# Start-up ordering of the memory-KV projection, padded x transposes, and the low-rank gate projection moved to four column tiles

A Trainium2 kernel in Tile, reviewed for correctness before it was run.

## The reference

~~~python
import math
import jax, jax.numpy as jnp
from jax import lax
import numpy as np
D_MODEL = 2048
BATCH = 1
SEQ = 256
DEPTH = 1
DEC_BATCH = 1
DEC_SEQ = 32
PAST_LEN = 128
CHUNK = 64
Q_BLOCK = 128
N_MEM = 256
EPS = 1e-6
NEG_INF = -1e30
GLA_HEADS = 4
GLA_DK = 128
GLA_DV = 256
GLA_GATE_RANK = 16
GLA_GATE_NORM = 16.0
DIFF_HEADS = 4
DIFF_DH = 64
DIFF_DV = 128
MEM_HEADS = 4
MEM_DH = 128
REL_BUCKETS = 32
REL_MAX_DIST = 128
D_FF = 5504
GLA_QK = GLA_HEADS * GLA_DK
GLA_V = GLA_HEADS * GLA_DV
DIFF_QK = DIFF_HEADS * 2 * DIFF_DH
DIFF_V = DIFF_HEADS * DIFF_DV
MEM_W = MEM_HEADS * MEM_DH
MIX_WIDTH = GLA_V + DIFF_V + MEM_W
SPLITS = (GLA_QK, GLA_QK, GLA_V, GLA_V, GLA_GATE_RANK, DIFF_QK, DIFF_QK, DIFF_V, MEM_W)
IN_WIDTH = GLA_QK * 2 + GLA_V * 2 + GLA_GATE_RANK + DIFF_QK * 2 + DIFF_V + MEM_W
kernel_name = 'hybrid_gla_diffattn_memory_macaron_step'
def rmsnorm(x, g):
    xf = x.astype(jnp.float32)
    y = xf * lax.rsqrt(jnp.mean(xf * xf, axis=-1, keepdims=True) + EPS)
    return (y * g.astype(jnp.float32)).astype(x.dtype)
def swiglu(x, w_in, w_out):
    gate, up = jnp.split(x @ w_in, 2, axis=-1)
    return (jax.nn.silu(gate) * up) @ w_out
def rel_bucket(rel):
    nb = REL_BUCKETS // 2
    max_exact = nb // 2
    ret = jnp.where(rel > 0, nb, 0)
    n = jnp.abs(rel)
    nf = jnp.maximum(n, 1).astype(jnp.float32)
    large = max_exact + (jnp.log(nf / max_exact) / math.log(REL_MAX_DIST / max_exact)
                         * (nb - max_exact)).astype(jnp.int32)
    large = jnp.minimum(large, nb - 1)
    return ret + jnp.where(n < max_exact, n, large)
def rel_bias(q_pos, k_pos, table):
    b = rel_bucket(k_pos[None, :] - q_pos[:, None])
    return jnp.transpose(table.astype(jnp.float32)[b], (2, 0, 1))
def project_groups(h, lp):
    B, T, _ = h.shape
    idx = np.cumsum(np.array(SPLITS))[:-1].tolist()
    gq, gk, gv, gr, glr, dq, dk, dv, mq = jnp.split(h @ lp['w_in'], idx, axis=-1)
    f32 = jnp.float32
    gq = gq.reshape(B, T, GLA_HEADS, GLA_DK).astype(f32) * (GLA_DK ** -0.5)
    gk = gk.reshape(B, T, GLA_HEADS, GLA_DK).astype(f32)
    gv = gv.reshape(B, T, GLA_HEADS, GLA_DV).astype(f32)
    gg = jax.nn.log_sigmoid((glr @ lp['w_gla_g2'] + lp['b_gla_g']).astype(f32)) / GLA_GATE_NORM
    gg = gg.reshape(B, T, GLA_HEADS, GLA_DK)
    dq = rmsnorm(dq.reshape(B, T, DIFF_HEADS, 2, DIFF_DH), lp['diff_q_norm'])
    dk = rmsnorm(dk.reshape(B, T, DIFF_HEADS, 2, DIFF_DH), lp['diff_k_norm'])
    dv = dv.reshape(B, T, DIFF_HEADS, DIFF_DV)
    mq = rmsnorm(mq.reshape(B, T, MEM_HEADS, MEM_DH), lp['mem_q_norm'])
    return gq, gk, gv, gr, gg, dq, dk, dv, mq
def gla_chunk(s0, q, k, v, g):
    b = jnp.cumsum(g, axis=2)
    qe = q * jnp.exp(b)
    ke = k * jnp.exp(-b)
    C = q.shape[2]
    causal = jnp.tril(jnp.ones((C, C), dtype=bool))
    a = jnp.where(causal, jnp.einsum('bhid,bhjd->bhij', qe, ke), 0.0)
    o = jnp.einsum('bhcd,bhde->bhce', qe, s0) + jnp.einsum('bhij,bhje->bhie', a, v)
    b_last = b[:, :, -1:, :]
    s1 = jnp.exp(b_last[:, :, 0, :, None]) * s0 + jnp.einsum('bhjd,bhje->bhde', k * jnp.exp(b_last - b), v)
    return s1, o
def diff_lambda_value(lam_params, layer):
    l = lam_params.astype(jnp.float32)
    lam_init = 0.8 - 0.6 * math.exp(-0.3 * layer)
    lam = jnp.exp(jnp.sum(l[0] * l[1])) - jnp.exp(jnp.sum(l[2] * l[3])) + lam_init
    return lam, lam_init
def diff_attend(q, k, v, q_pos, k_pos, lam, table):
    s = jnp.einsum('bqhcd,bkhcd->bhcqk', q.astype(jnp.float32), k.astype(jnp.float32)) * (DIFF_DH ** -0.5)
    s = s + rel_bias(q_pos, k_pos, table)[None, :, None]
    visible = (k_pos[None, :] // CHUNK) <= (q_pos[:, None] // CHUNK)
    p = jax.nn.softmax(jnp.where(visible, s, NEG_INF), axis=-1)
    a = p[:, :, 0] - lam * p[:, :, 1]
    return jnp.einsum('bhqk,bkhd->bqhd', a, v.astype(jnp.float32))
def mem_kv(mem, lp):
    B, M, _ = mem.shape
    k, v = jnp.split(rmsnorm(mem, lp['mem_norm']) @ lp['w_mem_kv'], 2, axis=-1)
    k = rmsnorm(k.reshape(B, M, MEM_HEADS, MEM_DH), lp['mem_k_norm'])
    return k, v.reshape(B, M, MEM_HEADS, MEM_DH)
def mem_attend(q, k, v):
    s = jnp.einsum('bqhd,bmhd->bhqm', q.astype(jnp.float32), k.astype(jnp.float32)) * (MEM_DH ** -0.5)
    p = jax.nn.softmax(s, axis=-1)
    return jnp.einsum('bhqm,bmhd->bqhd', p, v.astype(jnp.float32))
def merge(gla_o, gla_r, diff_o, mem_o, lam_init, lp, dtype):
    B, T = gla_o.shape[:2]
    g = rmsnorm(gla_o, lp['gla_out_norm']) * jax.nn.silu(gla_r.reshape(B, T, GLA_HEADS, GLA_DV).astype(jnp.float32))
    d = rmsnorm(diff_o, lp['diff_out_norm']) * (1.0 - lam_init)
    cat = jnp.concatenate([g.reshape(B, T, GLA_V), d.reshape(B, T, DIFF_V), mem_o.reshape(B, T, MEM_W)], axis=-1)
    return cat.astype(dtype) @ lp['w_o']
def mix_prompt(h, mem, lp, table, layer):
    B, S, _ = h.shape
    gq, gk, gv, gr, gg, dq, dk, dv, mq = project_groups(h, lp)
    n = S // CHUNK
    def to_chunks(t):
        return t.reshape(B, n, CHUNK, t.shape[2], t.shape[3]).transpose(1, 0, 3, 2, 4)
    s0 = jnp.zeros((B, GLA_HEADS, GLA_DK, GLA_DV), jnp.float32)
    gla_state, oc = lax.scan(lambda st, xs: gla_chunk(st, xs[0], xs[1], xs[2], xs[3]), s0,
                             (to_chunks(gq), to_chunks(gk), to_chunks(gv), to_chunks(gg)))
    gla_o = oc.transpose(1, 0, 3, 2, 4).reshape(B, S, GLA_HEADS, GLA_DV)
    lam, lam_init = diff_lambda_value(lp['diff_lambda'], layer)
    nb = S // Q_BLOCK
    k_pos = jnp.arange(S)
    q_blocks = dq.reshape(B, nb, Q_BLOCK, DIFF_HEADS, 2, DIFF_DH).swapaxes(0, 1)
    pos_blocks = k_pos.reshape(nb, Q_BLOCK)
    ob = lax.map(lambda xs: diff_attend(xs[0], dk, dv, xs[1], k_pos, lam, table), (q_blocks, pos_blocks))
    diff_o = ob.swapaxes(0, 1).reshape(B, S, DIFF_HEADS, DIFF_DV)
    mk, mv = mem_kv(mem, lp)
    mem_o = mem_attend(mq, mk, mv)
    y = merge(gla_o, gr, diff_o, mem_o, lam_init, lp, h.dtype)
    return y, (dk.reshape(B, S, DIFF_HEADS, 2 * DIFF_DH), dv, gla_state, mk, mv)
def mix_sample(h, past_k, past_v, gla_s0, mem_k, mem_v, lp, table, layer):
    B, T, _ = h.shape
    P = past_k.shape[1]
    gq, gk, gv, gr, gg, dq, dk, dv, mq = project_groups(h, lp)
    gla_state, o = gla_chunk(gla_s0.astype(jnp.float32), gq.transpose(0, 2, 1, 3), gk.transpose(0, 2, 1, 3),
                             gv.transpose(0, 2, 1, 3), gg.transpose(0, 2, 1, 3))
    gla_o = o.transpose(0, 2, 1, 3)
    lam, lam_init = diff_lambda_value(lp['diff_lambda'], layer)
    k_all = jnp.concatenate([past_k.reshape(B, P, DIFF_HEADS, 2, DIFF_DH).astype(dk.dtype), dk], axis=1)
    v_all = jnp.concatenate([past_v.astype(dv.dtype), dv], axis=1)
    q_pos = P + jnp.arange(T)
    k_pos = jnp.arange(P + T)
    diff_o = diff_attend(dq, k_all, v_all, q_pos, k_pos, lam, table)
    mem_o = mem_attend(mq, mem_k, mem_v)
    y = merge(gla_o, gr, diff_o, mem_o, lam_init, lp, h.dtype)
    return y, (dk.reshape(B, T, DIFF_HEADS, 2 * DIFF_DH), dv, gla_state)
def conformer_layer(x, mix, lp):
    x = x + 0.5 * swiglu(rmsnorm(x, lp['norm_ffn1']), lp['w_ffn1_in'], lp['w_ffn1_out'])
    y, state = mix(rmsnorm(x, lp['norm_mix']))
    x = x + y
    x = x + 0.5 * swiglu(rmsnorm(x, lp['norm_ffn2']), lp['w_ffn2_in'], lp['w_ffn2_out'])
    return rmsnorm(x, lp['norm_final']), state
def setup_inputs(seed: int = 0) -> dict:
    key = jax.random.key(seed)
    ks = list(jax.random.split(key, 32))
    f32 = jnp.float32
    def nrm(shape, scale):
        return jax.random.normal(ks.pop(), shape, f32) * scale
    def gain(shape):
        return 1.0 + nrm(shape, 0.02)
    D, L = D_MODEL, DEPTH
    return {
        'x_prompt': nrm((BATCH, SEQ, D), 1.0),
        'x_sample': nrm((DEC_BATCH, DEC_SEQ, D), 1.0),
        'mem_prompt': nrm((BATCH, N_MEM, D), 1.0),
        'cache_diff_k': nrm((L, DEC_BATCH, PAST_LEN, DIFF_HEADS, 2 * DIFF_DH), 1.0),
        'cache_diff_v': nrm((L, DEC_BATCH, PAST_LEN, DIFF_HEADS, DIFF_DV), 1.0),
        'state_gla': nrm((L, DEC_BATCH, GLA_HEADS, GLA_DK, GLA_DV), 0.5),
        'cache_mem_k': nrm((L, DEC_BATCH, N_MEM, MEM_HEADS, MEM_DH), 1.0),
        'cache_mem_v': nrm((L, DEC_BATCH, N_MEM, MEM_HEADS, MEM_DH), 1.0),
        'rel_bias_table': nrm((REL_BUCKETS, DIFF_HEADS), 0.5),
        'norm_ffn1': gain((L, D)),
        'w_ffn1_in': nrm((L, D, 2 * D_FF), D ** -0.5),
        'w_ffn1_out': nrm((L, D_FF, D), D_FF ** -0.5),
        'norm_mix': gain((L, D)),
        'w_in': nrm((L, D, IN_WIDTH), D ** -0.5),
        'w_gla_g2': nrm((L, GLA_GATE_RANK, GLA_QK), GLA_GATE_RANK ** -0.5),
        'b_gla_g': nrm((L, GLA_QK), 0.1),
        'gla_out_norm': gain((L, GLA_DV)),
        'diff_q_norm': gain((L, DIFF_DH)),
        'diff_k_norm': gain((L, DIFF_DH)),
        'diff_lambda': nrm((L, 4, DIFF_DH), 0.1),
        'diff_out_norm': gain((L, DIFF_DV)),
        'mem_norm': gain((L, D)),
        'w_mem_kv': nrm((L, D, 2 * MEM_W), D ** -0.5),
        'mem_q_norm': gain((L, MEM_DH)),
        'mem_k_norm': gain((L, MEM_DH)),
        'w_o': nrm((L, MIX_WIDTH, D), MIX_WIDTH ** -0.5),
        'norm_ffn2': gain((L, D)),
        'w_ffn2_in': nrm((L, D, 2 * D_FF), D ** -0.5),
        'w_ffn2_out': nrm((L, D_FF, D), D_FF ** -0.5),
        'norm_final': gain((L, D)),
    }
def reference(x_prompt, x_sample, mem_prompt, cache_diff_k, cache_diff_v, state_gla, cache_mem_k, cache_mem_v,
              rel_bias_table, norm_ffn1, w_ffn1_in, w_ffn1_out, norm_mix, w_in, w_gla_g2, b_gla_g, gla_out_norm,
              diff_q_norm, diff_k_norm, diff_lambda, diff_out_norm, mem_norm, w_mem_kv, mem_q_norm, mem_k_norm,
              w_o, norm_ffn2, w_ffn2_in, w_ffn2_out, norm_final):
    yp, ys = x_prompt, x_sample
    pk, pv, pg, pmk, pmv, sk, sv, sg = [], [], [], [], [], [], [], []
    for l in range(DEPTH):
        lp = {
            'norm_ffn1': norm_ffn1[l], 'w_ffn1_in': w_ffn1_in[l], 'w_ffn1_out': w_ffn1_out[l],
            'norm_mix': norm_mix[l], 'w_in': w_in[l], 'w_gla_g2': w_gla_g2[l], 'b_gla_g': b_gla_g[l],
            'gla_out_norm': gla_out_norm[l], 'diff_q_norm': diff_q_norm[l], 'diff_k_norm': diff_k_norm[l],
            'diff_lambda': diff_lambda[l], 'diff_out_norm': diff_out_norm[l], 'mem_norm': mem_norm[l],
            'w_mem_kv': w_mem_kv[l], 'mem_q_norm': mem_q_norm[l], 'mem_k_norm': mem_k_norm[l], 'w_o': w_o[l],
            'norm_ffn2': norm_ffn2[l], 'w_ffn2_in': w_ffn2_in[l], 'w_ffn2_out': w_ffn2_out[l],
            'norm_final': norm_final[l],
        }
        yp, (dk_p, dv_p, g_p, mk_p, mv_p) = conformer_layer(
            yp, lambda h: mix_prompt(h, mem_prompt, lp, rel_bias_table, l), lp)
        ys, (dk_s, dv_s, g_s) = conformer_layer(
            ys, lambda h: mix_sample(h, cache_diff_k[l], cache_diff_v[l], state_gla[l], cache_mem_k[l],
                                     cache_mem_v[l], lp, rel_bias_table, l), lp)
        pk.append(dk_p); pv.append(dv_p); pg.append(g_p); pmk.append(mk_p); pmv.append(mv_p)
        sk.append(dk_s); sv.append(dv_s); sg.append(g_s)
    return (yp, ys, jnp.stack(pk), jnp.stack(pv), jnp.stack(pg), jnp.stack(pmk), jnp.stack(pmv),
            jnp.stack(sk), jnp.stack(sv), jnp.stack(sg))
_first_inputs = setup_inputs
def setup_inputs(seed=0):
    import zlib
    import numpy as np
    out = dict(_first_inputs(seed))
    spreads = {}
    factors = {'norm_ffn1': 4.902,
     'gla_out_norm': 51.148,
     'diff_q_norm': 8.0,
     'diff_k_norm': 2.814,
     'diff_out_norm': 46.325,
     'mem_norm': 8.213,
     'mem_q_norm': 27.716,
     'mem_k_norm': 7.113,
     'norm_ffn2': 7.839,
     'norm_final': 7.594,
     'cache_diff_k': 3.55,
     'cache_diff_v': 7.324}
    for name, (base, spread) in spreads.items():
        noise = np.random.default_rng([zlib.crc32(name.encode()), seed]).standard_normal(out[name].shape)
        drawn = base * np.exp(spread * noise) if base else spread * noise
        out[name] = __import__('jax').numpy.asarray(drawn.astype(out[name].dtype))
    for name, factor in factors.items():
        out[name] = (out[name] * factor).astype(out[name].dtype)
    return out
_narrow_inputs = setup_inputs
def setup_inputs(seed=0):
    out = dict(_narrow_inputs(seed))
    wider = {'cache_mem_k': 3.49,
     'cache_mem_v': 3.45,
     'gla_out_norm': 3.98,
     'diff_out_norm': 4.06,
     'norm_ffn2': 3.69,
     'norm_final': 3.12}
    for name, times in wider.items():
        mean = out[name].mean()
        out[name] = (mean + times * (out[name] - mean)).astype(out[name].dtype)
    return out
_drawn_inputs = setup_inputs
def setup_inputs(seed=0):
    import zlib
    import numpy as np
    out = dict(_drawn_inputs(seed))
    spreads = {}
    factors = {}
    for name, (base, spread) in spreads.items():
        noise = np.random.default_rng([zlib.crc32(name.encode()), seed]).standard_normal(out[name].shape)
        drawn = base * np.exp(spread * noise) if base else spread * noise
        out[name] = __import__('jax').numpy.asarray(drawn.astype(out[name].dtype))
    for name, factor in factors.items():
        out[name] = (out[name] * factor).astype(out[name].dtype)
    return out
~~~

## The kernel before

This version passed the check below.

Parts that the change does not touch are left out, as marked.

~~~python
import math
from collections import deque
from contextlib import ExitStack
import concourse.bass as bass
import concourse.tile as tile
from concourse import mybir
from concourse.masks import make_identity
from concourse._compat import with_exitstack
F32 = mybir.dt.float32
F32R = mybir.dt.float32r
I32 = mybir.dt.int32
AF = mybir.ActivationFunctionType
ALU = mybir.AluOpType
AX = mybir.AxisListType
PSUM = bass.MemoryType.PSUM
DRAM = bass.MemoryType.DRAM
P = 128
NT = 288
NS = 320
D = 2048
KB = 16
NF = 43
EPS = 1e-6
NEG = -1e30
LAM0 = 0.8 - 0.6 * math.exp(-0.0)
TT = ((0, 128), (128, 128), (256, 32))
ACT_SET = "natural_log_exp_and_others"
C_GQ, C_GK, C_GV, C_GR, C_GLR, C_DQ, C_DK, C_DV, C_MQ = 0, 512, 1024, 2048, 3072, 3088, 3600, 4112, 4624
G_MEM, G_F1, G_MQ, G_MIX, G_F2, G_FIN, G_BG, G_GO, G_DO, G_DQ, G_N = 0, 16, 32, 33, 49, 65, 81, 85, 87, 88, 89
AHEAD = 3
# ... lines 31 to 39 left out
):
    nc = tc.nc
    pe, dve, act, sp = nc.tensor, nc.vector, nc.scalar, nc.sync
    def pool(name, bufs=1, **kw):
        return ctx.enter_context(tc.tile_pool(name=name, bufs=bufs, **kw))
    const = pool("const")
    wsp = pool("wsp", 3)
    wrp = pool("wrp", 4)
    c4p = pool("c4p", 6)
    sqp = pool("sqp", 2)
    smp = pool("smp", 14)
    psm = pool("psm", 2, space=PSUM)
    ps1 = pool("ps1", 2, space=PSUM)
    ps2 = pool("ps2", 1, space=PSUM)
    dram = pool("dram", 1, space=DRAM)
    def c4(name):
        return c4p.tile([P, 1024], F32, tag="c4", name=name)
    def s1(name):
        return ps1.tile([P, 512], F32, tag="s1", name=name)
    def s2(name):
        return ps2.tile([P, 2, 512], F32, tag="s2", name=name)
    def sm(name):
        return smp.tile([P, 32], F32, tag="sm", name=name)
    def sq2(name):
        return sqp.tile([P, 2, NT], F32, tag="sq", name=name)
    def mm(out, lhsT, rhs, start=True, stop=True):
        pe.matmul(out, lhsT, rhs, start=start, stop=stop)
    def tr(out, in_):
        k = in_.shape[0]
        pe.transpose(out, in_, ident[:k, :k])
    def tt(out, a, b, op):
        dve.tensor_tensor(out, a, b, op=op)
    def mul(out, a, b):
        dve.tensor_tensor(out, a, b, op=ALU.mult)
    def ts(out, a, s):
        dve.tensor_scalar(out, a, s, None, op0=ALU.mult)
    def stt(out, a, s, b, op0, op1):
        dve.scalar_tensor_tensor(out, a, s, b, op0=op0, op1=op1)
    def split(hi, lo, src):
        act.copy(hi, src)
        tt(lo, src, hi.bitcast(F32), ALU.subtract)
    def gscale(out, src, g):
        act.activation(out, src, AF.Copy, scale=g)
    def gsplit(hi, lo, src, g):
        gscale(hi, src, g)
        stt(lo, src, g, hi.bitcast(F32), ALU.mult, ALU.subtract)
    def exp_tables():
        act.preload_act_table_set(ACT_SET)
    chunks = []
    def add_group(w, r0, nks, cols, nc_):
        for nk in nks:
            chunks.append((w, r0, nk, cols, nc_))
            r0 += nk * P
    HALVES = ((0, 22), (22, 43))
    def kparts(n):
        return [4] * (n // 4) + ([n % 4] if n % 4 else [])
    def add_ffn(wi, wo):
        F = NF * P
# ... lines 98 to 103 left out
                    f += 2
                else:
                    add_group(wi, 0, [4] * 4, [f * P, F + f * P], 128)
                    f += 1
            for g in range(8):
                add_group(wo, a * P, kparts(b - a), [g * 256], 256)
    MIX = [(k, c, g) for k, c, n in (("dq", C_DQ, 2), ("dk", C_DK, 2), ("mq", C_MQ, 2), ("dv", C_DV, 2),
                                     ("gr", C_GR, 4), ("glr", C_GLR, 1), ("gk", C_GK, 2), ("gq", C_GQ, 2),
                                     ("gv", C_GV, 4)) for g in range(n)]
    for g in range(2):
        add_group(w_mem_kv[0], 0, [2] * 8, [g * 512], 512)
    add_ffn(w_ffn1_in[0], w_ffn1_out[0])
    for kind, c0, g in MIX:
        if kind == "glr":
            add_group(w_in[0], 0, [16], [c0], 16)
        else:
            add_group(w_in[0], 0, [4] * 4, [c0 + g * 256], 256)
    for r0 in (1024, 0):
        for g in range(8):
            add_group(w_o[0], r0, [4] * 2, [g * 256], 256)
    add_ffn(w_ffn2_in[0], w_ffn2_out[0])
    staged, halved = {}, {}
    nxt = [0, 0, 0]
    def load_chunk(i):
        w, r0, nk, cols, nc_ = chunks[i]
        t = wsp.tile([P, 1024], F32, tag="ws", name=f"ws{i}")
        n = nc_ * len(cols)
        v = t[:, :nk * n].rearrange("p (k c) -> p k c", c=n)
        for j, c0 in enumerate(cols):
            sp.dma_start(v[:, :, j * nc_:(j + 1) * nc_],
                         w[r0:r0 + nk * P, c0:c0 + nc_].rearrange("(k p) c -> p k c", p=P))
        staged[i] = t
    def split_chunk(i):
        w, r0, nk, cols, nc_ = chunks[i]
        n = nc_ * len(cols)
        t = staged.pop(i)
        wh = wrp.tile([P, 1024], F32R, tag="wh", name=f"wh{i}")
        wl = wrp.tile([P, 1024], F32R, tag="wl", name=f"wl{i}")
        split(wh[:, :n * nk], wl[:, :n * nk], t[:, :n * nk])
        halved[i] = tuple(a[:, :nk * n].rearrange("p (k c) -> p k c", c=n) for a in (wh, wl))
    def loads_to(i):
        while nxt[0] <= min(i, len(chunks) - 1):
            load_chunk(nxt[0])
            nxt[0] += 1
    def splits_to(i):
        while nxt[1] <= min(i, len(chunks) - 1):
            split_chunk(nxt[1])
            nxt[1] += 1
    def consume():
        i = nxt[2]
        nxt[2] += 1
        a = AHEAD if i >= 6 else 2
        splits_to(i + a)
        loads_to(i + a + 3)
        return chunks[i][2], halved.pop(i)
    class Thread:
        def __init__(self, lag):
            self.q, self.lag, self.ready = deque(), lag, 0
        def add(self, fn, mark=None, lag=None, delay=1, after=None):
            if not self.q:
                self.ready = max(self.ready, nxt[2] + delay)
            self.q.append((fn, mark, self.lag if lag is None else lag, after))
        def can(self):
            return self.q and self.ready <= nxt[2] and (self.q[0][3] is None or self.q[0][3] in done)
        def step(self):
            fn, mark, lag, after = self.q.popleft()
# ... lines 170 to 175 left out
        def pipe(self, steps, n, mark=None, lags=None):
            rounds = n + max(age for st in steps for _, age in st)
            for r in range(rounds):
                for k, st in enumerate(steps):
                    todo = [(fn, r - age) for fn, age in st if 0 <= r - age < n]
                    if todo:
                        self.add(lambda todo=todo: [fn(i) for fn, i in todo], lag=lags[k] if lags else None)
            if mark:
                self.add(lambda: None, mark)
    done = set()
    t_main, t_mem, t_diff, t_gla = threads = [Thread(1), Thread(2), Thread(2), Thread(2)]
# ... lines 187 to 191 left out
    def need(mark):
        while mark not in done:
            t = next(t for t in threads if any(x[1] == mark for x in t.q))
            t.step()
    def gemm(nchunk, xs, nblk=2):
        ps = psm.tile([P, 2, 512], F32, tag="m", name=f"m{nxt[2]}")
        k = 0
        for ci in range(nchunk):
            nk, (wh, wl) = consume()
            for part in range(2):
                for b in range(nblk):
                    cs = slice(b * P, (b + 1) * P)
                    o = ps[:, b, :NT]
                    for j in range(nk):
                        xh, xl = xs(k + j)
                        if part == 0:
                            mm(o, wh[:, j, cs], xh, ci == 0 and j == 0, False)
                            mm(o, wh[:, j, cs], xl, False, False)
                        else:
                            mm(o, wl[:, j, cs], xh, False, ci == nchunk - 1 and j == nk - 1)
            k += nk
            if ci < nchunk - 1:
                side()
        return ps
    fstack = [None]
    def open_ffn():
        st = ExitStack()
        fstack[0] = (st, st.enter_context(tc.tile_pool(name=f"h{nxt[2]}", bufs=1)),
                     st.enter_context(tc.tile_pool(name=f"ft{nxt[2]}", bufs=1)))
    def close_ffn():
        fstack[0][0].close()
    open_ffn()
    ft = fstack[0][2]
    gmem = ft.tile([16, P], F32, name="gmem")
    sp.dma_start(gmem, mem_norm.rearrange("o (r c) -> (o r) c", c=P))
    mems = {}
    def load_mem(j, parts=1):
        t = mems[j] = c4(f"mem{j}").rearrange("p (m c) -> p m c", c=512)
        src = mem_prompt[0, :, j * 512:(j + 1) * 512].rearrange("(m p) c -> p m c", p=P)
        n = 512 // parts
        for k in range(parts):
            cs = slice(k * n, (k + 1) * n)
            sp.dma_start(t[:, :, cs], src[:, :, cs])
            if parts > 1:
                loads_to(k)
    load_mem(0, 2)
    load_mem(1)
    loads_to(2)
    xtiles = {}
    def load_x(half, t):
        t0, n = TT[t]
        a = c4(f"x{half}{t}")
        src = x_prompt[0, t0:t0 + n] if t < 2 else x_sample[0]
        sp.dma_start(a[:n, :], src[:, half * 1024:(half + 1) * 1024])
        xtiles[half, t] = a
    garow = ft.tile([17, P], F32, name="garow")
    exp_tables()
    ident = const.tile([P, P], F32, name="ident")
    make_identity(nc, ident)
    ones = const.tile([P, P], F32, name="ones")
    dve.memset(ones, 1.0)
    x_res = const.tile([P, KB, NT], F32, name="x_res")
    G = const.tile([P, G_N], F32, name="G")
    lam = const.tile([P, 1], F32, name="lam")
    uh = const.tile([P, KB, NS], F32R, name="uh")[:, :, :NT]
    ul = const.tile([P, KB, NS], F32R, name="ul")[:, :, :NT]
    acc = const.tile([P, NT], F32, name="acc")
    dkc = const.tile([P, 4, P], F32, name="dkc")
    dvc = const.tile([P, 512], F32, name="dvc")
    Bx = const.tile([P, 4, 384], F32, name="Bx")
    Bs = const.tile([P, 160], F32, name="Bs")
    mkn = ft.tile([P, P], F32, name="mkn")
    gdk = const.tile([P, 64], F32, name="gdk")
    mats = const.tile([P, 442], F32, name="mats")
    bcols, tri, smask = mats[:, 0:2], mats[:, 2:130], mats[:, 130:418]
    def gcol(i):
        return G[:, i:i + 1]
    def rsq(out, src, n, rows=P, scale=1.0, tiles=None):
        w = src.shape[1]
        v, r, t = tiles or (sm(f"rs{k}")[:rows, :w] for k in range(3))
        dve.tensor_scalar(v, src, 1.0 / n, EPS, op0=ALU.mult, op1=ALU.add)
        act.activation(r, v, AF.Ln)
        act.activation(r, r, AF.Exp, scale=-0.5)
        mul(t, v, r)
        stt(t, t, -0.5 * scale, r, ALU.mult, ALU.mult)
        stt(out, t, 1.5 * scale, r, ALU.add, ALU.mult)
    def rsq_all(out, sums, v, n, t=None):
        ps = s1("sums")
        mm(ps[:, :NT], ones, sums)
        rsq(out, ps[:, :NT], n, tiles=(v, out, sums if t is None else t))
    T3 = (0, 128, 160)
    def tok_sums(ps, block):
        for t, t0 in enumerate(T3):
            mm(ps[:, t:t + 1], block[:, t0:t0 + P], ones[:, 0:1])
    fresh = [True]
    def prep_sq(i):
        sq = sq2("sq")
        act.activation(sq, x_res[:, 2 * i:2 * i + 2, :], AF.Square)
        if fresh[0]:
            tt(acc, sq[:, 0, :], sq[:, 1, :], ALU.add)
            fresh[0] = False
        else:
            for j in range(2):
                tt(acc, acc, sq[:, j, :], ALU.add)
    def prep_u(i, g0):
        for b in (2 * i, 2 * i + 1):
            gsplit(uh[:, b, :], ul[:, b, :], x_res[:, b, :], gcol(g0 + b))
    def later_R(name):
        def f():
            w = sq2("rw")
            rsq_all(acc, acc, w[:, 0, :], float(D), w[:, 1, :])
            fresh[0] = True
        t_main.add(f, f"R_{name}")
    def Rb(n):
        return acc.unsqueeze(1).to_broadcast([P, n, NT])
    hp = fstack[0][1]
    mTh = hp.tile([P, 22, NS], F32R, tag="hh", name="mTh").rearrange("p a t -> p (a t)")[:, :4096]
    mTl = hp.tile([P, 22, NS], F32R, tag="hl", name="mTl").rearrange("p a t -> p (a t)")[:, :4096]
    mTh = mTh.rearrange("p (k m) -> p k m", m=256)
    mTl = mTl.rearrange("p (k m) -> p k m", m=256)
    mss = sm("mss")
    mrs = sm("mrs")
    pt = s1("gT")
    tr(pt[:, :16], gmem)
    act.copy(G[:, :16], pt[:, :16])
    def mem_piece(i):
        j, q = divmod(i, 2)
        for k in range(2):
            kb = 2 * i + k
            ps = s1(f"mt{kb}")[:, :256]
            for m in range(2):
                tr(ps[:, m * P:(m + 1) * P], mems[j][:, m, (2 * q + k) * P:(2 * q + k + 1) * P])
            gsplit(mTh[:, kb, :], mTl[:, kb, :], ps, gcol(G_MEM + kb))
    def mem_squares(j):
        for m in range(2):
            act.activation(mems[j][:, m, :], mems[j][:, m, :], AF.Square, accum_out=mss[:, 4 * m + j:4 * m + j + 1])
    def gains_a():
        pt = s1("gT")
        tr(pt[:, :17], garow)
        act.copy(G[:, 16:33], pt[:, :17])
    def x_step(i):
        half, o = divmod(i, 4)
        ps = s2(f"xt{i}")
        for b in range(2):
            for t, (t0, n) in enumerate(TT):
                c = (2 * o + b) * P
                tr(ps[:, b, t0:t0 + n], xtiles[half, t][:n, c:c + P])
        act.copy(x_res[:, 2 * i:2 * i + 2, :], ps[:, :, :NT])
        prep_u(i, G_F1)
        prep_sq(i)
    mkT_p, mv_p = {}, {}
    def mem_group(g):
        ps = psm.tile([P, 2, 512], F32, tag="m", name=f"mm{g}")
        if g == 0:
            mem_piece(0)
            splits_to(0)
            loads_to(3)
            load_mem(2)
            mem_piece(1)
            splits_to(1)
            loads_to(4)
        for ci in range(8):
            nk, (wh, wl) = consume()
            for part in range(2):
                for m in range(2):
                    ms = slice(m * P, (m + 1) * P)
                    for j in range(nk):
                        k = 2 * ci + j
                        if part == 0:
                            mm(ps[:, m, :], mTh[:, k, ms], wh[:, j, :], k == 0, False)
                            mm(ps[:, m, :], mTl[:, k, ms], wh[:, j, :], False, False)
                        else:
                            mm(ps[:, m, :], mTh[:, k, ms], wl[:, j, :], False, k == 15)
            if g == 0:
                if ci < 6:
                    mem_piece(ci + 2)
                if ci % 2 == 0:
                    mem_squares(ci // 2)
                if ci == 0:
                    load_mem(3)
                for c, h, t in ((1, 0, 0), (2, 0, 1), (2, 0, 2), (3, 1, 0), (5, 1, 1), (6, 1, 2)):
                    if c == ci:
                        load_x(h, t)
                if ci == 3:
                    sp.dma_start(garow[0:16, :], norm_ffn1.rearrange("o (r c) -> (o r) c", c=P))
                    sp.dma_start(garow[16:17, :], mem_q_norm)
                if ci == 6:
                    t_main.add(gains_a)
                    for i in range(8):
                        t_main.add(lambda i=i: x_step(i), f"x{i}")
            if ci < 7:
                side()
        return ps
    def view(name):
        return c4(name).rearrange("p (m c) -> p m c", c=512)
    psk = mem_group(0)
    km = ft.tile([P, 2, 512], F32, tag="km", name="km")
    ks = sm("ks")
    km8 = km.rearrange("p m (h d) -> p (m h) d", d=P)
    def km_r():
        sp.dma_start(mkn, mem_k_norm.partition_broadcast(P))
        dve.reduce_sum(mrs[:, 0:2], mss[:, 0:8].rearrange("p (m j) -> p m j", j=4), axis=AX.X)
        rsq(mrs[:, 2:4], mrs[:, 0:2], float(D))
    def km_0():
        for m in range(2):
            ts(km[:, m, :], psk[:, m, :], mrs[:, 2 + m:3 + m])
    def km_a():
        s = ft.tile([P, 2, 512], F32, tag="kq", name="kq")
        act.activation(s, km, AF.Square)
        dve.reduce_sum(ks[:, 0:8], s.rearrange("p m (h d) -> p (m h) d", d=P), axis=AX.X)
        rsq(ks[:, 8:16], ks[:, 0:8], 128.0)
    def km_b():
# ... lines 404 to 406 left out
    def km_c():
        mkT_p[0] = c4("mkT_p").rearrange("p (h m) -> p h m", m=256)
        for g in range(2):
            pv = s1(f"mkt{g}").rearrange("p (h m) -> p h m", m=256)
            for h in range(2):
                for m in range(2):
                    tr(pv[:, h, m * P:(m + 1) * P], km8[:, 4 * m + 2 * g + h, :])
            gscale(mkT_p[0][:, 2 * g:2 * g + 2, :], pv, gcol(G_MQ))
    side()
    t_mem.add(km_r, lag=3)
# ... lines 417 to 430 left out
    S = {}
    def lam_a():
        ld = S["ld"] = sq2("ld").rearrange("p a c -> p (a c)")[:, :256]
        sp.dma_start(ld, diff_lambda[0].rearrange("a d -> (a d)").unsqueeze(0).partition_broadcast(P))
        sp.dma_start(gdk, diff_k_norm.partition_broadcast(P))
        sp.dma_start(mats[:, 0:2], c_mats[:, 191:193])
        sp.dma_start(mats[:, 2:418], c_mats[:, 256:672])
    def lam_b():
        l4 = S.pop("ld").rearrange("p (a b d) -> p a b d", a=2, b=2)
        pr = sq2("pr").rearrange("p a c -> p (a c)")[:, :128].rearrange("p (a d) -> p a d", d=64)
        mul(pr, l4[:, :, 0, :], l4[:, :, 1, :])
        lt = S["lt"] = sm("lt")
        dve.reduce_sum(lt[:, 0:2], pr, axis=AX.X)
        act.activation(lt[:, 2:4], lt[:, 0:2], AF.Exp)
        stt(lam, lt[:, 2:3], LAM0, lt[:, 3:4], ALU.add, ALU.subtract)
    def gains_b():
        a = S["grow"] = c4("grow")[:, :P]
        for r, n, src in ((G_MIX, 16, norm_mix), (G_F2, 16, norm_ffn2), (G_FIN, 16, norm_final), (G_BG, 4, b_gla_g),
                          (G_GO, 2, gla_out_norm), (G_DO, 1, diff_out_norm)):
            sp.dma_start(a[r - 33:r - 33 + n, :], src.rearrange("o (r c) -> (o r) c", c=P))
        for c in range(2):
            sp.dma_start(a[G_DQ - 33:G_DQ - 32, c * 64:(c + 1) * 64], diff_q_norm)
    def gains_c():
        pt = s1("gT")
        n = G_N - 33
        tr(pt[:, :n], S.pop("grow")[:n, :])
        act.copy(G[:, 33:], pt[:, :n])
        ts(gcol(G_DO), gcol(G_DO), 1.0 - LAM0)
    def mks_a():
        S["mks"] = view("mks")
# ... lines 461 to 463 left out
    def mks_b(g):
        if g == 0:
            S["mkT_s"] = c4("mkT_s").rearrange("p (h m) -> p h m", m=256)
        pv = s1(f"mks{g}").rearrange("p (h m) -> p h m", m=256)
        for h in range(2):
            for m in range(2):
                tr(pv[:, h, m * P:(m + 1) * P], S["mks"][:, m, (2 * g + h) * P:(2 * g + h + 1) * P])
        gscale(S["mkT_s"][:, 2 * g:2 * g + 2, :], pv, gcol(G_MQ))
    def dks_a():
        S["dks"] = c4("dks")
        sp.dma_start(S["dks"][:, :512], cache_diff_k[0, 0].rearrange("p h d -> p (h d)"))
        sp.dma_start(dvc, cache_diff_v[0, 0].rearrange("p h d -> p (h d)"))
    def dks_b():
        pt_ = s1("dkst")
        for h in range(4):
            tr(pt_[:, h * P:(h + 1) * P], S["dks"][:, h * P:(h + 1) * P])
        gscale(dkc.rearrange("p h k -> p (h k)"), pt_, gcol(G_DQ))
    bias_d = dram.tile([4, 384], F32, name="bias_d")
    def bias_a():
        a = S["oh"] = c4("oh")
        sp.dma_start(a[:32, :384], c_onehot)
        sp.dma_start(a[:32, 384:388], rel_bias_table)
        sp.dma_start(a[:, 800:928], c_mats[:, 0:128])
    def bias_b():
        a = S["oh"]
        ps = s1("brow")
        mm(ps[:4, :384], a[:32, 384:388], a[:32, :384])
        act.copy(a[:4, 400:784], ps[:4, :384])
    def bias_c():
        sp.dma_start(bias_d, S["oh"][:4, 400:784])
    def bias_d_():
        a = S["hank"] = c4("hank").rearrange("p (h c) -> p h c", c=256)
        sp.dma_start(a, bass.AP(bias_d.tensor, bias_d.offset, [[1, P], [384, 4], [1, 256]]))
    def bias_e(g):
        pv = s1(f"bt{g}").rearrange("p (h c) -> p h c", c=256)
        for h in range(2):
            mm(pv[:, h, :], S["oh"][:, 800:928], S["hank"][:, 2 * g + h, :])
        act.copy(Bx[:, 2 * g:2 * g + 2, 128:384], pv)
    def bias_f():
        for h in range(4):
            sp.dma_start(Bs[32 * h:32 * h + 32, :], Bx[0:32, h, 128:288])
    def bias_g():
        dve.memset(Bx[0:64, :, 320:384], NEG)
        dve.tensor_copy(Bx[:, :, 0:128], Bx[:, :, 256:384])
    def wg2_a():
        a = c4("wg2")
        S["wg2"], S["glr"] = a[:16, :512], a[:16, 512:512 + NT]
        sp.dma_start(S["wg2"], w_gla_g2[0])
    def s0_a():
        a = S["s0"] = c4("s0_s").rearrange("p (h e) -> p h e", e=256)
        sp.dma_start(a, state_gla[0, 0].rearrange("h d e -> d h e"))
    for f in (lam_a, lam_b, gains_b, gains_c, mks_a, lambda: mks_b(0), lambda: mks_b(1), dks_a, dks_b, bias_a, bias_b, bias_c, bias_d_,
              lambda: bias_e(0), lambda: bias_e(1), bias_f, bias_g):
        t_mem.add(f, lag=4)
    t_mem.add(wg2_a)
    t_mem.add(s0_a, "prep")
    def ffn(tag, mark, g_next, final=False):
        hp, fp = fstack[0][1], fstack[0][2]
        def ft(nm, bufs):
            return fp.tile([P, 2, NT], F32, tag=nm, bufs=bufs, name=f"{nm}_{tag}")
        def u(k):
            return uh[:, k, :], ul[:, k, :]
        for half, (a, b) in enumerate(HALVES):
            hh = hp.tile([P, 22, NS], F32R, tag="hh", name=f"hh{tag}{half}")[:, :, :NT]
            hl = hp.tile([P, 22, NS], F32R, tag="hl", name=f"hl{tag}{half}")[:, :, :NT]
            f = a
            while f < b:
                pair = f + 1 < b
                n = 2 if pair else 1
# ... lines 533 to 535 left out
                sg = ft("sg", 2)[:, :n]
                mul(gs, ps[:, :n, :NT], Rb(n))
                act.activation(gs, gs, AF.Silu)
                mul(sg, gs, Rb(n))
                if pair:
                    side()
# ... lines 542 to 545 left out
                hm = ft("hm", 1)[:, :n]
                mul(hm, up, sg)
                split(hh[:, f - a:f - a + n, :], hl[:, f - a:f - a + n, :], hm)
                f += n
                if f == NF:
                    exp_tables()
                side()
            for g in range(8):
                ps = gemm(len(kparts(b - a)), lambda k: (hh[:, k, :], hl[:, k, :]))
                xs = x_res[:, 2 * g:2 * g + 2, :]
                if final and half == 1 and g == 7:
                    sq = sq2("sql")
                    last_sq.append(sq)
# ... lines 559 to 561 left out
                else:
                    stt(xs, ps[:, :, :NT], 0.5, xs, ALU.mult, ALU.add)
                if half == 1:
                    if final:
                        final_pair(g)
# ... lines 567 to 569 left out
                side()
    ffn("a", "R_ffn1", G_MIX)
    need("prep")
    close_ffn()
    mstack = ExitStack()
    t4p = mstack.enter_context(tc.tile_pool(name="t4p", bufs=8))
    mxp = mstack.enter_context(tc.tile_pool(name="mxp", bufs=1))
    tlp = mstack.enter_context(tc.tile_pool(name="tlp", bufs=2))
    ttp = mstack.enter_context(tc.tile_pool(name="ttp", bufs=3))
    def t4(name, dt=F32):
        return t4p.tile([P, 4, NT], dt, tag="t4", name=name)
    def tL(name):
        return tlp.tile([P, 768], F32, tag="tL", name=name)
    def tT(name):
        return ttp.tile([P, 512], F32, tag="tT", name=name)
    cdh = mxp.tile([P, 8, NT], F32R, name="cdh")
    cdl = mxp.tile([P, 8, NT], F32R, name="cdl")
    aTs = [mxp.tile([P, NT], F32, name=f"aT{i}") for i in range(2)]
    for a in aTs:
        dve.memset(a, 0.0)
    dec = mxp.tile([P, 4, 5], F32, name="dec")
    junk = mxp.tile([P, P], F32, name="junk")
    glr = S["glr"]
    rsm = mxp.tile([P, 9], F32, name="rsm")
    rsd = mxp.tile([P, 18], F32, name="rsd")
    osum = mxp.tile([P, 18], F32, name="osum")
    M = {}
    MS = 128 ** -0.5
# ... lines 598 to 670 left out
    DS = 64 ** -0.5
# ... lines 672 to 695 left out
    def dv_a(t):
        t0, n = TT[t]
        if t == 0:
            M["dvt"] = mxp.tile([P, 3, 512], F32, tag="tk", name="dvt")
# ... lines 700 to 706 left out
    SEG_P, SEG_S = ((0, 128), (128, 384)), ((0, 160),)
# ... lines 708 to 721 left out
    def diff_s(i):
        st = M["diff", i]
        ps = st["s"]
        L = st["L"] = tL("dL")[:, :768 if i < 4 else 320].rearrange("p (c k) -> p c k", c=2)
# ... lines 726 to 851 left out
    def gla_kdt(t):
        t0, n = TT[t]
        if t == 0:
            M["kdt"] = mxp.tile([P, 3, 512], F32, tag="tk", name="kdt")
# ... lines 856 to 859 left out
    def gla_v(h):
# ... lines 861 to 869 left out
        for b in range(2):
            tr(ps[:32, b * P:(b + 1) * P], raw[:, b, 256:288])
        act.copy(M["gvt"][2][:32, hs], ps[:32, :256])
    def gla_A(h):
        ke, qe = M["S"], M["GB"]
        ps = s1("gA")
        for t, (t0, n) in enumerate(TT):
            mm(ps[:n, t0:t0 + n], ke[:, h, t0:t0 + n], qe[:, h, t0:t0 + n])
        aT = aTs[h % 2]
        for t in range(2):
            ts_ = slice(t * P, (t + 1) * P)
            dve.copy_predicated(aT[:, ts_], tri.bitcast(I32), ps[:, ts_])
        dve.copy_predicated(aT[:32, 256:288], tri[:32, 0:32].bitcast(I32), ps[:32, 256:288])
        kdt, gvt = M["kdt"], M["gvt"]
        pk = M["gK", h] = s2("gK")
        ps_ = M["gKs", h] = s1("gKs")
        for c in range(4):
            r = slice(64 * (c % 2), 64 * (c % 2) + 64)
            mm(pk[:, c % 2, 256 * (c // 2):256 * (c // 2) + 256], kdt[r, c // 2, h * P:(h + 1) * P],
               gvt[c // 2][r, h * 256:(h + 1) * 256])
        mm(ps_[:, :256], kdt[0:32, 2, h * P:(h + 1) * P], gvt[2][0:32, h * 256:(h + 1) * 256])
        st = M["st", h] = c4("st").rearrange("p (c e) -> p c e", e=256)
        act.copy(st.rearrange("p (a b) e -> p a b e", b=2)[:, :, 0, :], pk[:, 0, :].rearrange("p (a e) -> p a e", e=256))
    def gla_B(h):
        st = M["st", h]
        po, pS = M.pop(("gK", h))[:, 1, :], M.pop(("gKs", h))
        stt(st[:, 1, :], st[:, 0, :], dec[:, h, 1:2], po[:, 0:256], ALU.mult, ALU.add)
        stt(st[:, 2, :], st[:, 1, :], dec[:, h, 2:3], st[:, 2, :], ALU.mult, ALU.add)
# ... lines 898 to 900 left out
    def gla_C(h):
        st = M.pop(("st", h))
        aT, qe, gvt, s0 = aTs[h % 2], M["GB"], M["gvt"], S["s0"]
        sp.dma_start(gla_state_prompt[0, 0, h], st[:, 3, :])
        sp.dma_start(gla_state_sample[0, 0, h], M.pop(("ss", h))[:, :256])
        ps = s2("go")
        for b in range(2):
            vs = slice(h * 256 + b * P, h * 256 + (b + 1) * P)
            es = slice(b * P, (b + 1) * P)
            mm(ps[:, b, 0:128], gvt[0][:, vs], aT[:, 0:128], True, False)
            mm(ps[:, b, 64:128], st[:, 0, es], qe[:, h, 64:128], False, True)
            mm(ps[:, b, 128:256], gvt[1][:, vs], aT[:, 128:256], True, False)
            mm(ps[:, b, 128:192], st[:, 1, es], qe[:, h, 128:192], False, False)
            mm(ps[:, b, 192:256], st[:, 2, es], qe[:, h, 192:256], False, True)
            mm(ps[:, b, 256:288], gvt[2][0:32, vs], aT[0:32, 256:288], True, False)
            mm(ps[:, b, 256:288], s0[:, h, es], qe[:, h, 256:288], False, True)
        if h % 2 == 0:
            M["O", h // 2] = t4("O")
        O = M["O", h // 2][:, 2 * (h % 2):2 * (h % 2) + 2, :]
# ... lines 920 to 927 left out
    def gla_D(h):
        sq = M.pop(("gsq", h))
        O = M["O", h // 2][:, 2 * (h % 2):2 * (h % 2) + 2, :]
        r = M["gr", h] = tT("gr")[:, :NT]
        rsq_all(r, sq[:, 0, :], sq[:, 1, :], 256.0)
        mul(O, O, M["sgr"][h // 2][:, 2 * (h % 2):2 * (h % 2) + 2, :])
    def gla_E(h):
        r = M.pop(("gr", h))
        if h % 2 == 0:
            M["cat", h // 2] = (t4("gch", F32R), t4("gcl", F32R))
        for b in range(2):
            o = M["O", h // 2][:, 2 * (h % 2) + b, :]
            stt(o, o, gcol(G_GO + b), r, ALU.mult, ALU.mult)
        js = slice(2 * (h % 2), 2 * (h % 2) + 2)
        ch, cl = M["cat", h // 2]
        split(ch[:, js, :], cl[:, js, :], M["O", h // 2][:, js, :])
    later_R("mix")
    def u(k):
        return uh[:, k, :], ul[:, k, :]
    for kind, c0, g in MIX:
        if kind == "glr":
            ps = psm.tile([P, 2, 512], F32, tag="m", name="mglr")
            nk, (wh, wl) = consume()
            for j in range(nk):
                o = ps[:16, 0, :NT]
                mm(o, wh[:, j, :], uh[:, j, :], j == 0, False)
                mm(o, wh[:, j, :], ul[:, j, :], False, False)
                mm(o, wl[:, j, :], uh[:, j, :], False, j == nk - 1)
            mul(glr, ps[:16, 0, :NT], acc[:16, :])
            for f in (lambda: gla_z(0), lambda: gla_z(1), gla_g1, gla_g2):
                t_gla.add(f)
            t_gla.add(gla_g3, "E1")
            t_gla.add(gla_g4)
            side()
            continue
        ps = gemm(4, u)
        need("R_mix")
        pv = ps[:, :, :NT]
        if kind in ("mq", "dq", "dk", "dv", "gk"):
            if g == 0:
                M[kind] = t4(kind)
            mul(M[kind][:, 2 * g:2 * g + 2, :], pv, Rb(2))
        if kind == "gr":
            if g % 2 == 0:
                M.setdefault("sgr", []).append(t4("sgr"))
            raw = M["sgr"][g // 2][:, 2 * (g % 2):2 * (g % 2) + 2, :]
            mul(raw, pv, Rb(2))
        elif kind == "gk" and g == 1:
            for j in range(2):
                t_gla.add(lambda j=j: gla_k1(j))
                t_gla.add(lambda j=j: gla_k2(j), lag=1)
        elif kind == "mq" and g == 1:
            head_sums(t_mem, "mq", ones[:, 0:1], 128.0, 1, rsm, MS)
            t_mem.pipe([[(mem_a, 0), (mem_c, 2), (mem_b, 1), (mem_e, 0)], [(mem_n, 0)]], 5, "mem", lags=(1, 2))
        elif kind == "dq" and g == 1:
            head_sums(t_diff, "dq", bcols, 64.0, 2, rsd, DS)
        elif kind == "dk" and g == 1:
            t_diff.pipe([[(dk_b, 1), (dk_a, 0)]], 3)
        elif kind == "dv" and g == 1:
            for t in range(3):
                t_diff.add(lambda t=t: dv_a(t), lag=1)
            t_diff.pipe([[(diff_a, 0), (diff_c, 2), (diff_b, 1), (diff_s, 0)], [(diff_e, 0)], [(diff_n, 0)]], 5,
                        lags=(1, 1, 2))
            t_diff.add(dv_out, lag=1)
            t_diff.add(od_a)
            for k in range(3):
                t_diff.add(lambda k=k: od_b(k), "diff" if k == 2 else None, lag=1)
        elif kind == "gq":
            need("E1")
            raw = sq2("gqraw")
            mul(raw, pv, Rb(2))
            qe = M["GB"][:, 2 * g:2 * g + 2, :]
            stt(qe, raw, 128 ** -0.5, qe, ALU.mult, ALU.mult)
        elif kind == "gv":
            if g == 0:
                need("mem")
                need("diff")
                M["gvt"] = [c4(f"gvt{t}") for t in range(3)]
            raw = M["gv", g] = tL("gvraw")[:, :2 * NT].rearrange("p (b t) -> p b t", t=NT)
            mul(raw, pv, Rb(2))
            def f0(g=g):
                if g:
# ... lines 1010 to 1016 left out
            if g == 0:
                for t in range(3):
                    t_gla.add(lambda t=t: gla_kdt(t), lag=1, after="diff")
                t_gla.add(silu_r, lag=0)
            t_gla.add(f1, lag=1)
            t_gla.add(lambda g=g: gla_B(g), lag=1)
            t_gla.add(lambda g=g: gla_C(g), lag=1)
            if g == 3:
                t_gla.add(lambda: gla_D(3), delay=2)
                t_gla.add(lambda: gla_E(3), "gla")
        side()
    for half in range(2):
        if half == 1:
            need("gla")
        for g in range(8):
            if half == 0:
                ps = gemm(2, lambda k: (cdh[:, k, :], cdl[:, k, :]))
            else:
                ps = gemm(2, lambda k: tuple(a[:, k % 4, :] for a in M["cat", k // 4]))
# ... lines 1036 to 1044 left out
    Y = {}
    last_sq = []
    def final_pair(g):
# ... lines 1048 to 1052 left out
        xg = fstack[0][2].tile([P, 2, NT], F32, tag="sg", bufs=2, name="xg")
# ... lines 1054 to 1098 left out
_INS = ['x_prompt', 'x_sample', 'mem_prompt', 'cache_diff_k', 'cache_diff_v', 'state_gla', 'cache_mem_k',
# ... lines 1100 to 1102 left out
_OUTS = [(1, 256, 2048), (1, 32, 2048), (1, 1, 256, 4, 128), (1, 1, 256, 4, 128), (1, 1, 4, 128, 256),
# ... lines 1104 to 1125 left out
def kernel(**inputs):
# ... lines 1127 to 1134 left out
    for name, a in given + list(zip(("c_mats", "c_onehot"), _consts())):
        arrays[f"in_{name}_dram"] = a
        args.append(nc.dram_tensor(f"in_{name}_dram", a.shape, _mybir.dt.from_np(a.dtype), kind="ExternalInput").ap())
    for i, shape in enumerate(_OUTS):
        args.append(nc.dram_tensor(f"out_{i}_dram", shape, _mybir.dt.float32, kind="ExternalOutput").ap())
# ... lines 1140 to 1145 left out
~~~

## The change

The change shortens the start of the kernel and the small gate projection. The first weight chunk and the first memory block are loaded and split piece by piece, so that the first products start early, and dummy matmuls keep the PE clock warm. The 32-row x tiles are zero-padded so that every transpose is a full 128×128. The 16-column gate projection folds the norm gain into the weights, runs as plain fp32 on four 32-column PE tiles, and lets a replicated, zero-padded `w_gla_g2` add up the four partial sums.

~~~diff
--- before.py
+++ after.py
@@ -121,26 +121,46 @@
     for r0 in (1024, 0):
         for g in range(8):
             add_group(w_o[0], r0, [4] * 2, [g * 256], 256)
     add_ffn(w_ffn2_in[0], w_ffn2_out[0])
-    staged, halved = {}, {}
+    staged, halved, first = {}, {}, []
     nxt = [0, 0, 0]
     def load_chunk(i):
         w, r0, nk, cols, nc_ = chunks[i]
         t = wsp.tile([P, 1024], F32, tag="ws", name=f"ws{i}")
         n = nc_ * len(cols)
         v = t[:, :nk * n].rearrange("p (k c) -> p k c", c=n)
         for j, c0 in enumerate(cols):
-            sp.dma_start(v[:, :, j * nc_:(j + 1) * nc_],
-                         w[r0:r0 + nk * P, c0:c0 + nc_].rearrange("(k p) c -> p k c", p=P))
+            src = w[r0:r0 + nk * P, c0:c0 + nc_].rearrange("(k p) c -> p k c", p=P)
+            if i == 0:
+                for k in range(nk):
+                    sp.dma_start(v[:, k, :], src[:, k, :])
+                    if k + 1 < nk:
+                        mem_block(k + 1)
+            else:
+                sp.dma_start(v[:, :, j * nc_:(j + 1) * nc_], src)
         staged[i] = t
+    def gate_chunk(i):
+        t = staged.pop(i)
+        wg = wrp.tile([P, 1024], F32R, tag="wh", name=f"wg{i}").bitcast(F32)[:, :KB * 32]
+        wrp.tile([P, 1024], F32R, tag="wl", name=f"wgl{i}")
+        dve.memset(wg, 0.0)
+        wv = wg.rearrange("p (k c) -> p k c", c=32)
+        mul(wv[:, :, 0:16], t[:, :KB * 16].rearrange("p (k c) -> p k c", c=16),
+            G[:, G_MIX:G_MIX + KB].unsqueeze(2).to_broadcast([P, KB, 16]))
+        halved[i] = wv
     def split_chunk(i):
         w, r0, nk, cols, nc_ = chunks[i]
+        if nc_ == 16:
+            return gate_chunk(i)
         n = nc_ * len(cols)
         t = staged.pop(i)
         wh = wrp.tile([P, 1024], F32R, tag="wh", name=f"wh{i}")
         wl = wrp.tile([P, 1024], F32R, tag="wl", name=f"wl{i}")
-        split(wh[:, :n * nk], wl[:, :n * nk], t[:, :n * nk])
+        if i:
+            split(wh[:, :n * nk], wl[:, :n * nk], t[:, :n * nk])
+        else:
+            first.extend(lambda k=slice(k * n, (k + 1) * n): split(wh[:, k], wl[:, k], t[:, k]) for k in range(nk))
         halved[i] = tuple(a[:, :nk * n].rearrange("p (k c) -> p k c", c=n) for a in (wh, wl))
     def loads_to(i):
         while nxt[0] <= min(i, len(chunks) - 1):
             load_chunk(nxt[0])
@@ -224,24 +244,27 @@
     ft = fstack[0][2]
     gmem = ft.tile([16, P], F32, name="gmem")
     sp.dma_start(gmem, mem_norm.rearrange("o (r c) -> (o r) c", c=P))
     mems = {}
-    def load_mem(j, parts=1):
-        t = mems[j] = c4(f"mem{j}").rearrange("p (m c) -> p m c", c=512)
+    def load_mem(j, c0=0, c1=512):
+        if j not in mems:
+            mems[j] = c4(f"mem{j}").rearrange("p (m c) -> p m c", c=512)
         src = mem_prompt[0, :, j * 512:(j + 1) * 512].rearrange("(m p) c -> p m c", p=P)
-        n = 512 // parts
-        for k in range(parts):
-            cs = slice(k * n, (k + 1) * n)
-            sp.dma_start(t[:, :, cs], src[:, :, cs])
-            if parts > 1:
-                loads_to(k)
-    load_mem(0, 2)
+        sp.dma_start(mems[j][:, :, c0:c1], src[:, :, c0:c1])
+    def mem_block(k):
+        load_mem(0, k * P, (k + 1) * P)
+    mem_block(0)
+    loads_to(0)
+    load_mem(0, 2 * P, 4 * P)
+    loads_to(1)
     load_mem(1)
     loads_to(2)
     xtiles = {}
     def load_x(half, t):
         t0, n = TT[t]
         a = c4(f"x{half}{t}")
+        if n < P:
+            nc.gpsimd.memset(a, 0.0)
         src = x_prompt[0, t0:t0 + n] if t < 2 else x_sample[0]
         sp.dma_start(a[:n, :], src[:, half * 1024:(half + 1) * 1024])
         xtiles[half, t] = a
     garow = ft.tile([17, P], F32, name="garow")
@@ -249,8 +272,12 @@
     ident = const.tile([P, P], F32, name="ident")
     make_identity(nc, ident)
     ones = const.tile([P, P], F32, name="ones")
     dve.memset(ones, 1.0)
+    warm = psm.tile([P, 2, 512], F32, tag="m", name="warm")
+    def warm_up(n):
+        for _ in range(n):
+            mm(warm[:, 0, :P], ones, ones)
     x_res = const.tile([P, KB, NT], F32, name="x_res")
     G = const.tile([P, G_N], F32, name="G")
     lam = const.tile([P, 1], F32, name="lam")
     uh = const.tile([P, KB, NS], F32R, name="uh")[:, :, :NT]
@@ -310,19 +337,21 @@
     mTh = mTh.rearrange("p (k m) -> p k m", m=256)
     mTl = mTl.rearrange("p (k m) -> p k m", m=256)
     mss = sm("mss")
     mrs = sm("mrs")
+    warm_up(4)
     pt = s1("gT")
     tr(pt[:, :16], gmem)
     act.copy(G[:, :16], pt[:, :16])
+    warm_up(2)
+    def mem_row(kb):
+        ps = s1(f"mt{kb}")[:, :256]
+        for m in range(2):
+            tr(ps[:, m * P:(m + 1) * P], mems[kb // 4][:, m, kb % 4 * P:(kb % 4 + 1) * P])
+        gsplit(mTh[:, kb, :], mTl[:, kb, :], ps, gcol(G_MEM + kb))
     def mem_piece(i):
-        j, q = divmod(i, 2)
-        for k in range(2):
-            kb = 2 * i + k
-            ps = s1(f"mt{kb}")[:, :256]
-            for m in range(2):
-                tr(ps[:, m * P:(m + 1) * P], mems[j][:, m, (2 * q + k) * P:(2 * q + k + 1) * P])
-            gsplit(mTh[:, kb, :], mTl[:, kb, :], ps, gcol(G_MEM + kb))
+        mem_row(2 * i)
+        mem_row(2 * i + 1)
     def mem_squares(j):
         for m in range(2):
             act.activation(mems[j][:, m, :], mems[j][:, m, :], AF.Square, accum_out=mss[:, 4 * m + j:4 * m + j + 1])
     def gains_a():
@@ -334,35 +363,47 @@
         ps = s2(f"xt{i}")
         for b in range(2):
             for t, (t0, n) in enumerate(TT):
                 c = (2 * o + b) * P
-                tr(ps[:, b, t0:t0 + n], xtiles[half, t][:n, c:c + P])
+                tr(ps[:, b, t0:t0 + P], xtiles[half, t][:, c:c + P])
         act.copy(x_res[:, 2 * i:2 * i + 2, :], ps[:, :, :NT])
         prep_u(i, G_F1)
         prep_sq(i)
     mkT_p, mv_p = {}, {}
     def mem_group(g):
         ps = psm.tile([P, 2, 512], F32, tag="m", name=f"mm{g}")
+        def products(ci, js, part, wh, wl):
+            for m in range(2):
+                ms = slice(m * P, (m + 1) * P)
+                for j in js:
+                    k = 2 * ci + j
+                    if part == 0:
+                        mm(ps[:, m, :], mTh[:, k, ms], wh[:, j, :], k == 0, False)
+                        mm(ps[:, m, :], mTl[:, k, ms], wh[:, j, :], False, False)
+                    else:
+                        mm(ps[:, m, :], mTh[:, k, ms], wl[:, j, :], False, k == 15)
         if g == 0:
-            mem_piece(0)
             splits_to(0)
             loads_to(3)
             load_mem(2)
+            mem_row(0)
+            first[0]()
+            warm_up(4)
+            w0 = halved[0]
+            products(0, (0,), 0, *w0)
+            mem_row(1)
+            first[1]()
+            products(0, (0,), 1, *w0)
+            products(0, (1,), 0, *w0)
             mem_piece(1)
             splits_to(1)
             loads_to(4)
+            products(0, (1,), 1, *w0)
         for ci in range(8):
             nk, (wh, wl) = consume()
             for part in range(2):
-                for m in range(2):
-                    ms = slice(m * P, (m + 1) * P)
-                    for j in range(nk):
-                        k = 2 * ci + j
-                        if part == 0:
-                            mm(ps[:, m, :], mTh[:, k, ms], wh[:, j, :], k == 0, False)
-                            mm(ps[:, m, :], mTl[:, k, ms], wh[:, j, :], False, False)
-                        else:
-                            mm(ps[:, m, :], mTh[:, k, ms], wl[:, j, :], False, k == 15)
+                if g or ci:
+                    products(ci, range(nk), part, wh, wl)
             if g == 0:
                 if ci < 6:
                     mem_piece(ci + 2)
                 if ci % 2 == 0:
@@ -506,10 +547,12 @@
         dve.memset(Bx[0:64, :, 320:384], NEG)
         dve.tensor_copy(Bx[:, :, 0:128], Bx[:, :, 256:384])
     def wg2_a():
         a = c4("wg2")
-        S["wg2"], S["glr"] = a[:16, :512], a[:16, 512:512 + NT]
-        sp.dma_start(S["wg2"], w_gla_g2[0])
+        S["wg2"], S["glr"] = a[:, :512], a[:, 512:512 + NT]
+        dve.memset(S["wg2"], 0.0)
+        for j in range(4):
+            sp.dma_start(S["wg2"][32 * j:32 * j + 16, :], w_gla_g2[0])
     def s0_a():
         a = S["s0"] = c4("s0_s").rearrange("p (h e) -> p h e", e=256)
         sp.dma_start(a, state_gla[0, 0].rearrange("h d e -> d h e"))
     for f in (lam_a, lam_b, gains_b, gains_c, mks_a, lambda: mks_b(0), lambda: mks_b(1), dks_a, dks_b, bias_a, bias_b, bias_c, bias_d_,
@@ -946,15 +989,13 @@
         return uh[:, k, :], ul[:, k, :]
     for kind, c0, g in MIX:
         if kind == "glr":
             ps = psm.tile([P, 2, 512], F32, tag="m", name="mglr")
-            nk, (wh, wl) = consume()
-            for j in range(nk):
-                o = ps[:16, 0, :NT]
-                mm(o, wh[:, j, :], uh[:, j, :], j == 0, False)
-                mm(o, wh[:, j, :], ul[:, j, :], False, False)
-                mm(o, wl[:, j, :], uh[:, j, :], False, j == nk - 1)
-            mul(glr, ps[:16, 0, :NT], acc[:16, :])
+            nk, wg = consume()
+            for k in range(0, nk, 4):
+                for j in range(4):
+                    mm(ps[32 * j:32 * j + 32, 0, :NT], wg[:, k + j, :], x_res[:, k + j, :], k == 0, k + 4 == nk)
+            mul(glr, ps[:, 0, :NT], acc)
             for f in (lambda: gla_z(0), lambda: gla_z(1), gla_g1, gla_g2):
                 t_gla.add(f)
             t_gla.add(gla_g3, "E1")
             t_gla.add(gla_g4)
~~~

## The check

The check is the build for the chip, then a run in the instruction-level simulator with its race detector on. The run must end, and the outputs must be finite and agree with the reference within bounds. The ways it can end:

A. it passes
B. a data race: two accesses to the same memory (SBUF, PSUM or DRAM) that nothing orders, a PSUM bank conflict among them
C. a semaphore race: a wait that different increments can meet, or an increment or clear that is not ordered with a wait and can change what the wait sees
D. deadlock or hang: instructions wait on each other for ever, whether the build finds the cycle, the simulator stops, or the run times out
E. NaN or inf turns up in an output or on the way
F. wrong values: finite, but they differ from the reference by more than the check allows
G. a read of memory that was never written or still holds another tile's data, or an access out of bounds
H. the build refuses the kernel: no space, an operand or instruction that the hardware rules do not allow, or a check of the builder such as low-precision accumulation
I. the chip stops the program with an error

## The review, before the run

**Staging slots (`ws`, 3 buffers).** `splits_to(0)` now only records closures in `first`. `loads_to(3)` therefore comes in the code before `first[0]()` and `first[1]()` read `ws0`, although `ws3` needs that slot. A tile is released only after all its accessors, so the `ws3` DMA waits for both splits.

Those splits need the two chunk-0 DMAs, `wh0`/`wl0` (free), and ACT work in front of them that needs only `mem_block(0)`, `mem_block(1)` and `gmem`. All of those loads precede `ws3` on SP, so there is no cycle even with strictly in-order engines. `ws4` follows `splits_to(1)`, as before.

**Chunk 0 products.** The prelude issues (j0,p0), (j0,p1), (j1,p0), (j1,p1), each for both m.
- `k == 0` in part 0 starts each bank once. The stop is still at k=15.
- The loop skips only g=0, ci=0 (`if g or ci`), yet still calls `consume()`, so the counters match.
- Each product follows its `mem_row` and `first[...]`.
- The lambda default `k=slice(...)` binds per iteration.

**`mem_row` indices.** `kb // 4` and `kb % 4` reproduce the old (j, 2q+k). Pieces 0 and 1 run in the prelude and 2 to 7 in the loop. `mem_squares(0)` overwrites `mem0` after all eight of its transposes.

**PSUM.** Pools use 2×2 + 2×1 + 1×2 = 8 banks, and `warm` adds no tag.
- `warm` takes one `m` slot and `mm0` the other. `warm` is last written inside `mem_group(0)`, so `mm1` can have its slot.
- Nothing reads `warm`, and only PE writes it.

**x tiles.** The Pool memset precedes the DMA into `a[:n]` on the same tile, so Tile orders the two. The third transpose writes columns 256 to 383 of a 512-column bank, and only `:NT` is copied. The six `c4` slots turn over as before: x02 takes `mem0`'s slot after its squares at ci=0.

**Gate.**
- `gate_chunk` zeroes 512 columns and fills 16 of every 32 with w·g. `G_MIX` is ready, because `gains_c` runs before `need("prep")` and this chunk is split well into the mix phase.
- `x_res` is stable until the `w_o` phase, and `acc` holds R after `need("R_mix")`.
- Quadrant j sums k ≡ j mod 4, with `start` at k=0 and `stop` at k=12. Four groups are open in one bank, each in its own quadrant. The Trainium skill's PSUM page says a start clears bits per bank and written quadrant, so they are independent.
- Rows 16 to 31 of each quadrant are written zeros, so `mul(glr, ps[:, 0, :NT], acc)` reads no unwritten bytes.
- `wg2` is memset over 128 rows, then loaded at 32j..32j+15. A 128-row contraction therefore gives the sum of the four partials times the same weights.
- Both operands are true fp32 (`bitcast(F32)` and `x_res`), at least as accurate as the old three-product split.

**Least trust.**
- `wrp.tile(..., tag="wl", name=f"wgl{i}")` is never written or read. A slot is given at first write, so it should take none, but a builder might object to it.
- The body of `gla_z` is left out. It must use `S["wg2"]` and `glr` without its own `[:16]`. The old views were already 16 rows tall, so a further slice is unlikely.
- The simulator must keep four open groups apart by quadrant.

**Other semaphores and races.** There are no manual semaphores in the change, and Tile orders every new pair. The four `wg2` DMAs write disjoint partitions.

Chances: A 83%, B 2%, C 1%, D 3%, E 1%, F 4%, G 2%, H 4%, I 0%.

Forecast: A

## The result

The version passed the check. It also gave the right result on a Trainium2 chip.

## Which parts matter

Each of these was run through the same check:

- the change without its part at lines 356 to 956 (from `for m in range(2):`) of the kernel before: was refused by the build ("ValueError: too many values to unpack (expected 2) /   line 1190, in kernel: hybrid_step_kernel(tc, *args) /   line 998, in hybrid_step_kernel: nk, (wh, wl) = consume()")

## Why

The version passed the check and gave the right result on a chip. The places below are where it could have failed.

**Interface of the gate chunk.** `gate_chunk` stores one array, `halved[i] = wv`, where every other chunk stores a pair. The consumer was changed with it: `nk, wg = consume()`. The run without the change's part at lines 356 to 956 kept the old `nk, (wh, wl) = consume()` and stopped in the build with "too many values to unpack (expected 2)". The error is raised directly in `hybrid_step_kernel`, with no frame of `gemm` or `mem_group`, so it is the glr branch. That run shows that producer and consumer belong together. It stopped too early to test the values or the order of anything else in that part.

**Four accumulation groups in one bank.** Each product writes `ps[32 * j:32 * j + 32, 0, :NT]`, exactly one quadrant, and starts at k=0 and stops at k=12. The Trainium skill's PSUM page says that a start clears the written-bits of the bank in the quadrants written, so the start of j=1 leaves j=0 alone. Packing the groups at 16-row steps would have put two in one quadrant. Groups in one quadrant share their written-bits, and the same page does not count them as independent (not run).

**Zero padding.** `dve.memset(wg, 0.0)` covers 16×32 columns before `mul` fills 16 of each 32. Rows 16 to 31 of every quadrant are therefore written as zeros, and `mul(glr, ps[:, 0, :NT], acc)` reads only written words.

`dve.memset(S["wg2"], 0.0)` does the same for the second factor, followed by loads at `32 * j:32 * j + 16`. A contraction over 128 rows then adds the four partial sums. Without that memset the contraction over 128 rows would read unused rows that were never written or still hold another tile's data (not run). The gain is folded into `wg`, and `acc` supplies the per-token factor after `need("R_mix")` in the first trip of `MIX`.

**Time of the gate split.** In `MIX`, 32 chunks of dq, dk, mq and dv and 16 of gr precede glr. The split runs three chunks ahead, so it comes after `need("prep")` and after `gains_c` has written `G_MIX`.

**Staging slots.** `wsp` has three buffers. `loads_to(3)` now stands before `first[0]()` and `first[1]()`, which read `ws0`. The load of `ws3` waits for those later readers. They need the two loads of chunk 0, and the `mem_row` work before them on the same engines needs the first two blocks of `mem0` and `gmem`; all of these are issued on SP before `ws3`.

Putting `first[1]()` behind work that reads `mems[2]` would be risky. That load stands after `ws3` on SP, which would be waiting for `first[1]()` (not run).

**Chunk 0 once only.** The prelude issues j=0 and j=1 for both parts. `if g or ci` skips the same products in the loop, while `consume()` still advances the counter. Without the condition the `k == 0` start would run again and discard the prelude's sums. Since chunk 0 would be issued whole again, on a chip that would cost time rather than values (not run).

**PSUM space.** `warm` uses tag `m`, so the pools stay at 4+2+2 banks. Its last write comes before the first product of `mm0`, so its slot is free for the next `m` tile.

**x tiles.** `nc.gpsimd.memset(a, 0.0)` precedes the 32-row load on the same tile, which makes the 128-row transpose a read of written bytes. Columns 256 to 383 fit the 512-column bank, and only `:NT` is copied out. Six `c4` slots hold `mem0` to `mem3` and two x tiles. The seventh, `x02`, has its memset as first write, and that waits for `mem_squares(0)` at ci=0.

**Not settled.** The bodies of `gla_z` are left out. The correct result implies that they contract all four quadrants, but no run isolates this. No run that reached the simulator drops a memset or moves the order of the prelude, and none shows a time gained.

## On a chip

A simulator pass leaves open whether the chip keeps four open groups of one bank apart by quadrant; the PSUM skill page reports this as measured on trn2, and the chip run here gave the right result. Whether the `warm_up` products raise the PE clock in time is a matter of speed, on which nothing is shown.

## The review in hindsight

The forecast was right. The deciding steps were the quadrant argument, "Four groups are open in one bank, each in its own quadrant", together with the check that the padding rows are "written zeros", and the proof that everything `first[0]` and `first[1]` need precedes `ws3` on SP.

Its doubts were well placed. The never-written `wgl` tile was accepted by the build, and the `gla_z` lines could not be checked because they are left out.

Two steps are thin. The claim that plain fp32 is "at least as accurate as the old three-product split" was asserted, not worked out. The slot turnover was counted out only for `x02`; `x10`, `x11` and `x12` follow `mem_squares` 1, 2 and 3 in the same way, with the last pair both at ci=6 and the squares first in the code.

It did not check the new unpacking of `consume()` in the gate branch; its remark on the counters concerns chunk 0. It did not note that `halved` now holds two kinds of value, which is the one thing the extra run exposed.

## What to carry to other kernels

When a queue begins to hold a second kind of entry, check that each consumer unpacks the kind it will meet; half of such a change failed the build here. When several accumulation groups are open at once over the same columns of a PSUM bank, check that each lies in its own 32-partition quadrant and that every padding row read later is written. When a reader of a staged buffer moves behind the load that wants its slot, list the loads that the reader, and the work before it on its engines, needs and confirm that all of them on that load's queue are issued before it.
